# A change to a kernel

A Trainium2 kernel in raw Bass. Each change is traced through the code before it is run; then its result is given, and at the end why.

## The inputs

From the reference program:

~~~python
D_MODEL = 1024
BATCH = 1
SEQ = 256
DEPTH = 1
CHUNK = 64
D_MIX = D_MODEL
N_GROUPS = 4
GROUP_W = D_MIX // N_GROUPS
HEAD_DIM = 64
FOX_HEADS = GROUP_W // HEAD_DIM
FOX_DH = HEAD_DIM
Q_BLOCK = 128
FOX_BIAS_INIT = 2.0
GDN_HEADS = GROUP_W // HEAD_DIM
GDN_DK = HEAD_DIM
GDN_DV = HEAD_DIM
GDN_CONV = 4
HG_HEADS = GROUP_W // HEAD_DIM
HG_DK = HEAD_DIM
HG_DV = HEAD_DIM
HG_KW = HG_HEADS * HG_DK
GLA_HEADS = GROUP_W // HEAD_DIM
GLA_DV = HEAD_DIM
GLA_DK = HEAD_DIM // 2
GLA_KW = GLA_HEADS * GLA_DK
GLA_RANK = 16
GLA_NORM = 16.0
LA_BLOCK = 16
D_FF = ((8 * D_MODEL // 3 + 255) // 256) * 256
FFN_CONV = 3
EPS = 1e-6
IN_SIZES = (
    3 * GROUP_W, FOX_HEADS,
    3 * GROUP_W, GDN_HEADS, GDN_HEADS, GROUP_W,
    HG_KW, HG_KW, GROUP_W, GROUP_W,
    2 * GLA_KW, GROUP_W, GLA_RANK, GROUP_W,
)
IN_COLS = sum(IN_SIZES)
DEPTH_2 = 2
N_A_LAYERS = DEPTH_2 // 2
N_B_LAYERS = DEPTH_2 - N_A_LAYERS
CONV_WIDTH = 3
N_HEADS = 8
HEAD_DIM_2 = D_MODEL // (2 * N_HEADS)
def setup_inputs(seed=0):
    out = dict(first_inputs(seed))
    for name, value in second_inputs(seed + 1).items():
        if name != "x":
            out[name + "_2"] = value
    return out
def setup_inputs(seed=0):
    import zlib
    import numpy as np
    out = dict(_drawn_inputs(seed))
    spreads = {}
    factors = {'fox_b_f': 67.952, 'gla_b_gk': 3.324, 'ffn_conv_b': 2.87, 'g_pre_ple_2': 4.64}
    for name, (base, spread) in spreads.items():
        noise = np.random.default_rng([zlib.crc32(name.encode()), seed]).standard_normal(out[name].shape)
        drawn = base * np.exp(spread * noise) if base else spread * noise
        out[name] = jnp.asarray(drawn.astype(out[name].dtype))
    for name, factor in factors.items():
        out[name] = (out[name] * factor).astype(out[name].dtype)
    return out
~~~

## The kernel

This version passes the check below. Parts that the changes do not touch are left out, as marked.

~~~python
import math
from contextlib import ExitStack
import numpy as np
import concourse.bass as bass
from concourse import mybir
F = mybir.dt.float32
R = mybir.dt.float32r
I32 = mybir.dt.int32
ALU = mybir.AluOpType
ACT = mybir.ActivationFunctionType
AX = mybir.AxisListType.X
P = 128
TOK = 256
TT = TOK // P
D = 1024
KC = D // P
BLK = 2048
RING = 3
# ... lines 19 to 43 left out
SMALL = 28
# ... lines 45 to 47 left out
MASK = {n: i for i, n in enumerate(MASKS)}
# ... lines 49 to 56 left out
ROW, N_ROW = {}, 0
# ... lines 58 to 97 left out
def build(nc, weights, small_in, x_in, masks_in, ident_in, channel_in, row_in, w_gk_in, p_in, table_in,
# ... lines 99 to 102 left out
    with ExitStack() as ctx:
        sems = {}
        def sem(name):
            if name not in sems:
                sems[name] = ctx.enter_context(nc.semaphore(name))
            return sems[name]
# ... lines 109 to 111 left out
        w_hi = sb("w_hi", [P, RING, BLK], R)
        w_lo = sb("w_lo", [P, RING, BLK], R)
# ... lines 114 to 119 left out
        h_hi, h_lo = h_both[:, :, 0, :], h_both[:, :, 1, :]
        last_hi, last_lo = h_last[:, :, 0, :], h_last[:, :, 1, :]
        channel = sb("channel", [P, N_PC])
        row = sb("row", [P, N_ROW])
# ... lines 124 to 171 left out
        small_t = place([SMALL, TOK])
# ... lines 173 to 213 left out
        PS = ctx.enter_context(nc.psum_tensor("PS", [P, 8, 512], F))
        sq4 = xn.rearrange("p t n -> p (t n)").rearrange("p (b n) -> p b n", b=4)
# ... lines 216 to 265 left out
        sum_1 = sq[:, 0:512]
        r_1 = xn[:, 0, 768:1024]
        r_1_col = xn[:, 1, 768:772]
# ... lines 269 to 323 left out
        hi_ready, lo_ready, block_used = sem("hi_ready"), sem("lo_ready"), sem("block_used")
        bank_summed, x_chunk = sem("bank_summed"), sem("x_chunk")
        hi_chunk, lo_chunk = sem("hi_chunk"), sem("lo_chunk")
# ... lines 327 to 343 left out
            return KC * (p + (p > 5)) + c + 1
        block = ctx.enter_context(nc.Block())
        @block.sync
# ... lines 347 to 357 stand in the diff
                sp.dma_start(raw[:, 2, part], weights[1][:, part]).then_inc(done, 16)
            sp.dma_start(ident[:, :], ident_in).then_inc(sem("ident_and_channel"), 16)
            sp.dma_start(channel[:, KC:N_PC], channel_in[:, KC:N_PC]).then_inc(sem("ident_and_channel"), 16)
            def weights_in(n):
                sp.wait_ge(lo_ready, n - RING + 1)
                sp.dma_start(raw[:, n % RING, :], weights[n - 1]).then_inc(raw_loaded[n % RING], 16)
            def weights_in_pieces(n):
                sp.wait_ge(lo_ready, n - RING + 1)
                for piece in range(3):
                    rows = slice(32 * piece, 32 * piece + 32)
                    sp.dma_start(raw[rows, n % RING, :], weights[n - 1][rows]).then_inc(sem("piece_loaded"), 16)
                    pieces[0] += 1
                    sp.wait_ge(sem("piece_loaded"), 16 * pieces[0])
                sp.dma_start(raw[96:P, n % RING, :], weights[n - 1][96:P]).then_inc(raw_loaded[n % RING], 16)
# ... lines 372 to 378 stand in the diff
                weights_in(n)
            for n in (12, 13):
                weights_in_pieces(n)
            weights_in(14)
            whole = (N_BLOCKS - RING) // RING
            with sp.Fori(5, 1 + whole) as i:
                for s in range(RING):
                    sp.wait_ge(lo_ready, RING * i + (s - RING + 1))
                    sp.dma_start(raw[:, s, :], weights[bass.ds(RING * i + (s - 1), 1)].rearrange("a p n -> (a p) n")) \
# ... lines 388 to 390 left out
            for b in range(4):
                t, half = divmod(b, 2)
                sp.wait_ge(x_chunk, 7 * KC + b + 1)
                sp.dma_start(out[t * P:(t + 1) * P, half * 512:(half + 1) * 512], by_quarter[:, b, :]).then_inc(sem("stored"), 16)
            sp.wait_ge(sem("stored"), 16 * 4)
        @block.gpsimd
        def _(pool):
            own, count = sem("pool_own"), [0]
            def link(ins):
                count[0] += 1
                ins.then_inc(own, 1)
                pool.wait_ge(own, count[0])
# ... lines 403 to 406 left out
            link(pool.memset(table, NEG))
# ... lines 408 to 428 left out
            pool.dma_start(gain_row, last_gain_in.partition_broadcast(P)).then_inc(sem("table_loaded"), 16)
        @block.tensor
        def _(pe):
            def mm(o, lhs, rhs, start=True, stop=True):
                return pe.matmul(o, lhs, rhs, start=start, stop=stop)
            def block_ready(n):
                pe.wait_ge(hi_ready, n + 1)
                pe.wait_ge(lo_ready, n + 1)
            def columns(n0, slot, bank, operand, channel_major=True, middle=(), chunks=None):
                block_ready(n0)
                a_hi, a_lo = operand
                for f in range(2):
# ... lines 441 to 443 left out
                    for k in range(KC):
                        if chunks is not None and f == 0:
                            pe.wait_ge(lo_chunk, chunks + k)
# ... lines 447 to 471 left out
            def add(o, lhs, rhs, start=False, stop=False):
                return pe.matmul(o, lhs, rhs, start=start, stop=stop, skip_group_check=True)
            def columns_by_chunk(p, n0, banks, operand):
# ... lines 475 to 479 left out
                for k, lo in order:
                    pe.wait_ge(lo_chunk if lo else hi_chunk, chunk_at(p, k) if lo else hi_at(p, k))
                    for j, bank in enumerate(banks):
# ... lines 483 to 486 left out
                        elif second:
                            pe.wait_ge(hi_ready, n0 + 2)
                        elif k == 1 and j == 0 and not lo:
                            pe.wait_ge(lo_ready, n0 + 2)
# ... lines 491 to 503 left out
            def columns_by_part(n0, bank, low_last, middle, chunks=None):
                slot = n0 % RING
                def part(w, lo, first=False, last=False):
                    for f in range(2):
                        o = PS[:, bank, f * TOK:(f + 1) * TOK]
                        for k in range(KC):
                            if chunks is not None and f == 0 and lo:
                                pe.wait_ge(lo_chunk, chunks + k)
# ... lines 512 to 517 left out
                pe.wait_ge(hi_ready, n0 + 1)
                part(w_hi, False, first=True)
                if low_last:
                    pe.wait_ge(lo_ready, n0 + 1)
# ... lines 522 to 524 left out
                else:
                    part(w_hi, True)
                    middle()
                    pe.wait_ge(lo_ready, n0 + 1)
                    part(w_lo, False, last=True).then_inc(block_used, 1)
# ... lines 530 to 554 left out
            def mean_of_x(p, bank, total, by_token=False):
                if p == 0:
                    pe.wait_ge(*once("ones_set"))
                pe.wait_ge(sem("x_sum"), p + 1)
                last = add(PS[:, bank, 0:TOK], ones[:, :], total[:, 0:TOK], True, True)
                if by_token:
                    for t in range(TT):
                        last = add(PS[:, bank, TOK + 2 * t:TOK + 2 * t + 2], total[:, t * P:(t + 1) * P], ones[:, 0:2], False, True)
                last.then_inc(sem("x_ms"), 1)
# ... lines 564 to 625 left out
            def last_layer(p, q):
                def token_major(slot, operand, k0, b, bank, first, final):
# ... lines 628 to 630 left out
                    for kk in range(2):
                        at = slice(kk * D + half * 512, kk * D + (half + 1) * 512)
                        hi, lo = (a[:, k0 + kk, tok] for a in operand)
# ... lines 634 to 656 left out
                pe.wait_ge(hi_chunk, hi_at(p + 1, 0))
# ... lines 658 to 660 left out
                pe.wait_ge(hi_chunk, hi_at(p + 1, 1))
# ... lines 662 to 667 left out
                for k in range(2):
                    pe.wait_ge(lo_chunk, chunk_at(p + 1, k))
# ... lines 670 to 672 left out
                pe.wait_ge(hi_ready, n + 2)
                for k in (2, 3):
                    pe.wait_ge(hi_chunk, hi_at(p + 1, k))
                    for b in range(4):
                        part(1, b, k, a_hi, w_hi)
                pe.wait_ge(lo_ready, n + 2)
# ... lines 679 to 681 left out
                for k in (2, 3):
                    pe.wait_ge(lo_chunk, chunk_at(p + 1, k))
# ... lines 684 to 696 left out
                pe.wait_ge(hi_chunk, hi_at(p + 1, 5))
                pe.wait_ge(lo_chunk, chunk_at(p + 1, 5))
# ... lines 699 to 701 left out
                pe.wait_ge(hi_chunk, hi_at(p + 1, KC - 1))
                pe.wait_ge(lo_chunk, chunk_at(p + 1, KC - 1))
                block_ready(n + 3)
# ... lines 705 to 729 left out
                last.then_inc(sem("gate_sums"), 1)
            def first_columns():
                def small_products(k):
# ... lines 733 to 758 stand in the diff
                small_products(KC - 2)
# ... lines 760 to 766 stand in the diff
                                        ident[0:SMALL, 0:SMALL])
                last.then_inc(sem("small_turned"), 1)
            def gk_product():
                for t in range(TT):
                    last = mm(PS[:, 2, t * P:(t + 1) * P], gk_t[:, t * P:(t + 1) * P], w_gk)
# ... lines 772 to 780 stand in the diff
                    else:
                        block_ready(n)
                    if n > 4:
# ... lines 784 to 790 stand in the diff
                        ws_hi, ws_lo = w_hi[:, slot, at:at + P], w_lo[:, slot, at:at + P]
                        o = PS[:, bank, f * TOK:(f + 1) * TOK]
                        add(o, ws_hi, h_hi[:, k, :], k == 0, False)
                        add(o, ws_hi, h_lo[:, k, :], False, False)
                        last = add(o, ws_lo, h_hi[:, k, :], False, k == KC - 1)
                    else:
                        at = slice(k * 256, (k + 1) * 256)
                        o = PS[:, bank, f * 256:(f + 1) * 256]
                        add(o, h_hi[:, k, tok], w_hi[:, slot, at], k == 0, False)
                        add(o, h_hi[:, k, tok], w_lo[:, slot, at], False, False)
# ... lines 801 to 807 stand in the diff
                    if channel_major:
                        at = k * 256 + f * P
                        return add(o, w[:, slot, at:at + P], h[:, k, :], first, final)
                    return add(o, h[:, k, f * P:(f + 1) * P], w[:, slot, k * 256:(k + 1) * 256], first, final)
# ... lines 812 to 817 stand in the diff
                    last = product(w_lo, h_hi, k, False, k == KC - 1)
                return last
            def quarter(n, q):
                project(n, q // 2, range(4 * (q % 2), 4 * (q % 2) + 4))
# ... lines 822 to 983 left out
            def la_exponents(k, part):
# ... lines 985 to 991 left out
                for t in range(TT):
                    first, second = MASK["e1"] + 2 * k, MASK["tri"] if k == 3 and t == 1 else MASK["e1"] + 2 * k + 1
# ... lines 994 to 1043 left out
            def la_out():
                src = lambda h, t: tokm[:, t, TOKM["hg_i"] if h < 4 else TOKM["gla_v"], (h % 4) * DH:(h % 4 + 1) * DH]
                o = lambda h, t: PS[:, 6 + h // 4, t * 256 + (h % 4) * DH:t * 256 + (h % 4 + 1) * DH]
                pe.wait_ge(sem("proj_bank_read0"), BLOCK_OF["hg_i"] // 2 + 1)
# ... lines 1048 to 1058 left out
                for h in range(8):
                    last = add(o(h, 1), a_top[:, la_top_unit(h), :], src(h, 0), False, True)
                last.then_inc(sem("la_out"), 1)
# ... lines 1062 to 1076 stand in the diff
            project(5, 1)
            gdn_tokens((2,), 2)
            project(6, 0)
            project(6, 1)
            gdn_channels()
            project(7, 0)
            gdn_grams()
            project(7, 1)
            project(8, 0)
# ... lines 1086 to 1191 left out
            def ffn_and_ple(layer, p, q):
# ... lines 1193 to 1217 left out
                pe.wait_ge(hi_chunk, hi_at(p + 1, 0))
# ... lines 1219 to 1221 left out
                pe.wait_ge(hi_chunk, hi_at(p + 1, 1))
# ... lines 1223 to 1227 left out
                for k in range(2):
                    pe.wait_ge(lo_chunk, chunk_at(p + 1, k))
                    last = part(0, k, range(KC), h_lo, w_hi)
                last.then_inc(block_used, 1)
                pe.wait_ge(hi_ready, n + 2)
                for k in (2, 3):
                    pe.wait_ge(hi_chunk, hi_at(p + 1, k))
                    part(1, k, range(KC), h_hi, w_hi)
                pe.wait_ge(lo_ready, n + 2)
                for k in (2, 3):
                    part(1, k, range(KC), h_hi, w_lo)
                for k in (2, 3):
                    pe.wait_ge(lo_chunk, chunk_at(p + 1, k))
                    last = part(1, k, range(KC), h_lo, w_hi)
                last.then_inc(block_used, 1)
                pe.wait_ge(hi_chunk, hi_at(p + 1, 5))
                pe.wait_ge(lo_chunk, chunk_at(p + 1, 5))
                channel_rows(n + 2, (n + 2) % RING, (h_hi, h_lo), 4, False, False, lambda c: GATE_BANK[c // 2])
                mean_of_x(p + 1, 4, sum_x)
                pe.wait_ge(hi_chunk, hi_at(p + 1, 7))
                pe.wait_ge(lo_chunk, chunk_at(p + 1, 7))
# ... lines 1249 to 1335 left out
        def _(act):
# ... lines 1337 to 1340 left out
            def link(ins):
                mark(ins)
                act.wait_ge(own, count[0])
            def split(n, slot, lap, steady=True):
                act.wait_ge(raw_loaded[slot], 16 * lap)
                if steady:
                    act.wait_ge(block_used, n - (RING - 1))
                act.activation(w_hi[:, slot, :], raw[:, slot, :], ACT.Copy).then_inc(hi_ready, 1)
# ... lines 1349 to 1351 left out
            def prepare(p, splits_between=()):
                hi = operand_of(p)[0]
                for b in range(4):
                    for c in (2 * b, 2 * b + 1):
                        if p:
                            act.wait_ge(x_chunk, KC * (p - 1) + c + 1)
                        act.activation(hi[:, c, :], x[:, c, :], ACT.Identity, scale=ch(PREP[p], c)).then_inc(hi_chunk, 1)
                    act.activation(sq4[:, b, :], flat(x[:, 2 * b:2 * b + 2, :]), ACT.Square).then_inc(sem("x_squares"), 1)
                    for n in splits_between[b:b + 1]:
                        ahead(n)
            def prepare_led(p, query=lambda c: None):
                hi, row = operand_of(p)[0], KC * (p - 1)
                def high(c, updates):
                    act.wait_ge(x_chunk, row + updates)
                    act.activation(hi[:, c, :], x[:, c, :], ACT.Identity, scale=ch(PREP[p], c)).then_inc(hi_chunk, 1)
                def square(b, updates):
                    act.wait_ge(x_chunk, row + updates)
                    act.activation(sq4[:, b, :], flat(x[:, 2 * b:2 * b + 2, :]), ACT.Square).then_inc(sem("x_squares"), 1)
                high(2, 1)
                high(3, 2)
                square(1, 2)
                high(4, 4)
                square(0, 5)
# ... lines 1375 to 1377 left out
                square(2, 6)
# ... lines 1379 to 1382 left out
                high(7, 8)
                square(3, 8)
                query(5)
# ... lines 1386 to 1391 stand in the diff
                        act.wait_ge(raw_loaded[1], 16)
                    quarter = slice(b * BLK // 4, (b + 1) * BLK // 4)
                    act.activation(w_hi[:, 1, quarter], raw[:, 1, quarter], ACT.Copy) \
                        .then_inc(sem("quarter_hi") if b < 3 else hi_ready, 1)
                    for c in (2 * b, 2 * b + 1):
                        act.activation(h_hi[:, c, :], x[:, c, :], ACT.Identity, scale=ch(PREP[0], c)).then_inc(hi_chunk, 1)
# ... lines 1398 to 1408 stand in the diff
                at = 0
                for part in parts:
                    n = part.shape[1]
                    mark(act.activation(part, PS[:, bank, at:at + n], ACT.Ln, scale=1.0 / D, bias=eps[:, :]))
                    at += n
                act.wait_ge(own, count[0])
                if squared is not None:
                    mark(act.activation(squared, dst, ACT.Exp, scale=-1.0))
                    act.wait_ge(own, count[0])
                for part in parts:
                    ins = act.activation(part, part, ACT.Exp, scale=-0.5)
                ins.then_inc(sem("x_rstd"), 1)
# ... lines 1421 to 1432 left out
            def gate_half(n, half):
# ... lines 1434 to 1437 left out
                act.activation(w_hi[:, n % RING, part], raw[:, n % RING, part], ACT.Copy) \
                    .then_inc(hi_ready if half else sem("proj_by_act"), 1)
            def prepare_gate(p, n):
                hi = operand_of(p)[0]
                def high(c):
                    act.wait_ge(x_chunk, KC * (p - 1) + c + 1)
                    act.activation(hi[:, c, :], x[:, c, :], ACT.Identity, scale=ch(PREP[p], c)).then_inc(hi_chunk, 1)
                def square(b):
                    act.wait_ge(x_chunk, KC * (p - 1) + 2 * b + 2)
                    act.activation(sq4[:, b, :], flat(x[:, 2 * b:2 * b + 2, :]), ACT.Square).then_inc(sem("x_squares"), 1)
# ... lines 1448 to 1460 left out
            def squares_of_y(u, q, n_used):
                act.wait_ge(bank_summed, bank_sum(u, 1))
                act.activation(sq4[:, 3, 0:TOK], PS[:, 3, 0:TOK], ACT.Square).then_inc(sem("y_squares"), 1)
                for b in range(3):
                    act.wait_ge(bank_summed, bank_sum(u, b + 2))
                    act.activation(sq4[:, b, :], PS[:, b, :], ACT.Square).then_inc(sem("y_squares"), 1)
                act.wait_ge(block_used, n_used)
                act.activation(sq4[:, 3, TOK:512], PS[:, 3, TOK:512], ACT.Square).then_inc(sem("y_squares"), 1)
            def squares_and_operand(u, q, n_used, layer):
                act.wait_ge(bank_summed, bank_sum(u, 1))
                act.activation(sq4[:, 3, 0:TOK], PS[:, 3, 0:TOK], ACT.Square).then_inc(sem("y_squares"), 1)
                act.wait_ge(sem("parts_added"), low_base(1 + layer) + WIDE)
                act.activation(first_x, x[:, 0, :], ACT.Identity, scale=ch(PREP[u + 1]))
                for b in range(3):
                    act.wait_ge(bank_summed, bank_sum(u, b + 2))
                    act.activation(sq4[:, b, :], PS[:, b, :], ACT.Square).then_inc(sem("y_squares"), 1)
# ... lines 1477 to 1482 left out
                act.activation(sq4[:, 3, TOK:512], PS[:, 3, TOK:512], ACT.Square).then_inc(sem("y_squares"), 1)
# ... lines 1484 to 1488 left out
            def rstd_y(q):
                act.wait_ge(sem("y_ms"), q + 1)
                link(act.activation(r_y, PS[:, POST_BANK[q], 0:TOK], ACT.Ln, scale=1.0 / D, bias=eps[:, :]))
                act.activation(r_y, r_y, ACT.Exp, scale=-0.5).then_inc(sem("y_rstd"), 1)
            def mixed_hi(banks):
                for b in banks:
# ... lines 1495 to 1505 stand in the diff
                act.wait_ge(block_used, n + 1)
                for t in range(TT):
                    ins = act.activation(tokm[:, t, TOKM[MIX_ORDER[n]], :], PS[:, 4 + n % 2, t * GROUP:(t + 1) * GROUP],
                                         ACT.Copy, scale=r_1_col[:, 2 * t:2 * t + 1])
# ... lines 1510 to 1526 stand in the diff
                link(act.activation(gate_l, gate_z, ACT.Abs))
                link(act.activation(gate_l, gate_l, ACT.Exp, scale=-1.0))
# ... lines 1529 to 1543 left out
            def log_sigmoid(dst, k):
                s = sq[:, (k - 1) * 512:(k - 1) * 512 + dst.shape[1] * dst.shape[2]].rearrange("p (t n) -> p t n", t=TT)
                link(act.activation(s, dst, ACT.Abs))
                link(act.activation(s, s, ACT.Exp, scale=-1.0))
                act.activation(s, s, ACT.Ln, bias=1.0).then_inc(sem("logits_ln"), 1)
            def gdn_silu_qk():
                act.wait_ge(sem("gdn_taps"), 2)
                v = flat(chm[:, 0:4, :])
                act.activation(v, v, ACT.Silu).then_inc(sem("gdn_convolved"), 1)
            def silu_v_and_queries():
                act.wait_ge(sem("gdn_taps"), 3)
                v = flat(chm[:, 4:6, :])
                act.activation(v, v, ACT.Silu).then_inc(sem("gdn_convolved"), 1)
                act.wait_ge(sem("proj_bank_read0"), BLOCK_OF["hg_q"] // 2 + 1)
                v = flat(chm[:, 6:8, :])
                act.activation(v, v, ACT.Silu).then_inc(sem("queries_silu"), 1)
                act.preload_act_table_set(TABLES)
            def gdn_squares():
                act.wait_ge(sem("gdn_token_major"), 1)
                act.wait_ge(sem("gk_read"), 1)
                act.activation(sq, PS[:, 0:2, :].rearrange("p b n -> p (b n)"), ACT.Square).then_inc(once("gdn_squares")[0], 1)
# ... lines 1565 to 1573 left out
            def gdn_grams():
                act.wait_ge(*once("decay_logs"))
                act.activation(flat(dec_t), PS[:, 2, :], ACT.Exp).then_inc(once("decay")[0], 1)
# ... lines 1577 to 1579 left out
            def gdn_cx(lv):
                act.wait_ge(sem("cx"), lv + 1)
                act.activation(flat(y_gd), PS[:, 2, 0:8 * HALF], ACT.Copy).then_inc(sem("cx_copied"), 1)
# ... lines 1583 to 1614 left out
            def fox_turn():
                act.wait_ge(sem("fox_turned"), 1)
                act.activation(flat(fq_t), PS[:, 6, :], ACT.Copy, scale=ch("fox_qn"))
                act.activation(flat(fk_t), PS[:, 7, :], ACT.Copy, scale=ch("fox_kn")).then_inc(once("fox_copied")[0], 1)
# ... lines 1619 to 1637 left out
            def la_turn_keys():
                act.wait_ge(sem("hg_keys_turned"), 1)
                act.activation(flat(chm[:, 9:11, :]), PS[:, 2, :], ACT.Copy).then_inc(sem("la_keys"), 1)
# ... lines 1641 to 1656 left out
            def la_diagonals():
                act.wait_ge(sem("pairs_read"), 7)
                act.activation(a_la[0:CHUNK, :, 0:CHUNK], a_packed[0:CHUNK, :, :], ACT.Copy)
# ... lines 1660 to 1665 stand in the diff
            block_hi(4)
            gdn_last_tap(1, 2)
            block_hi(5)
# ... lines 1669 to 1876 left out
            def last_products(q):
                z = (s_gate, hidden, y_gate, y_up)
                def gate_sigmoid(b):
                    act.wait_ge(bank_summed, bank_sum(7, b + 1))
                    at = TOK + 2 * (b // 2)
                    act.activation(flat(z[b]), PS[:, LAST_GATE_BANK[b], :], ACT.Sigmoid, scale=r_x[:, at:at + 1]).then_inc(sem("gate_sigmoid"), 1)
                def square(b):
                    act.wait_ge(sem("ple_product"), 5 + b + 1)
                    act.activation(sq4[:, b, :], by_quarter[:, b, :], ACT.Square, accum_out=sum_of_squares[:, b:b + 1]) \
                        .then_inc(sem("y_squares"), 1)
# ... lines 1887 to 1904 left out
            def product_squares(b):
                act.wait_ge(sem("ple_product"), b + 1)
                act.activation(sq4[:, b, :], flat(prod[:, 2 * b:2 * b + 2, :]), ACT.Square).then_inc(sem("y_squares"), 1)
            ffn_and_ple(0, 3, 1)
            def query_hi(c):
                act.activation(h_hi[:, c, :], x[:, c, :], ACT.Identity, scale=ch("pre_mix1", c)).then_inc(sem("query_hi"), 1)
# ... lines 1911 to 1921 left out
            def copy_weights(h):
# ... lines 1923 to 1926 left out
                act.activation(flat(at_wt[:, h % 4, :, :]), PS[:, bank, 0:384], ACT.Copy).then_inc(sem("att_copied"), 1)
# ... lines 1928 to 1934 left out
            def head_squares(j):
                act.wait_ge(sem("heads_out"), j + 1)
                act.activation(head_sq[:, j % 2, 0, :], PS[:, (2, 2, 5, 4)[j], :], ACT.Square)
                act.activation(sq4[:, j, :], PS[:, (2, 2, 5, 4)[j], :], ACT.Square).then_inc(sem("head_squares"), 1)
# ... lines 1939 to 2008 left out
        def _(dve):
# ... lines 2010 to 2015 left out
            def link(ins):
                mark(ins)
                settle()
# ... lines 2019 to 2022 left out
            def split(n, slot):
                dve.wait_ge(hi_ready, n + 1)
                tt(w_lo[:, slot, :], raw[:, slot, :], w_hi[:, slot, :].bitcast(F), ALU.subtract).then_inc(lo_ready, 1)
# ... lines 2026 to 2029 left out
            def chunk_lo(p, c):
                hi, lo = operand_of(p)
                dve.wait_ge(hi_chunk, hi_at(p, c))
                stt(lo[:, c, :], x[:, c, :], ch(PREP[p], c), hi[:, c, :].bitcast(F), ALU.mult, ALU.subtract) \
                    .then_inc(lo_chunk, 1)
            def sum_of_three(p, dst):
                dve.wait_ge(sem("x_squares"), 4 * p + 2)
                link(tt(dst, sq4[:, 0, :], sq4[:, 1, :], ALU.add))
                dve.wait_ge(sem("x_squares"), 4 * p + 3)
                link(tt(dst, dst, sq4[:, 2, :], ALU.add))
            def sum_of_last(p, dst):
                dve.wait_ge(sem("x_squares"), 4 * p + 4)
                mark(tt(dst, dst, sq4[:, 3, :], ALU.add))
            def fold_sum(dst):
                settle()
                tt(dst[:, 0:TOK], dst[:, 0:TOK], dst[:, TOK:512], ALU.add).then_inc(sem("x_sum"), 1)
            def fold_rounded(dst):
# ... lines 2047 to 2049 left out
                link(tt(near, near, far, ALU.add))
# ... lines 2051 to 2056 left out
            for b in range(4):
# ... lines 2058 to 2060 left out
                else:
                    dve.wait_ge(hi_ready, 2)
                tt(w_lo[:, 1, quarter], raw[:, 1, quarter], w_hi[:, 1, quarter].bitcast(F), ALU.subtract) \
                    .then_inc(sem("quarter_lo") if b < 3 else lo_ready, 1)
                chunk_lo(0, 2 * b)
                chunk_lo(0, 2 * b + 1)
                if b == 1:
# ... lines 2068 to 2091 stand in the diff
                dve.wait_ge(*once("gates_exp"))
                mark(stt(lf, gate_z[:, :, 0:4], 0.0, gate_l[:, :, 0:4], ALU.min, ALU.subtract))
                mark(stt(gd, gate_z[:, :, 4:8], 0.0, gate_l[:, :, 4:8], ALU.max, ALU.add))
# ... lines 2095 to 2114 left out
            def gk_logs():
# ... lines 2116 to 2118 left out
                link(stt(la[:, :, 2, :], la[:, :, 2, :], 0.0, s, ALU.min, ALU.subtract))
# ... lines 2120 to 2123 left out
                signal(sem("gk_read"), 1)
            def gdn_scale(s, n):
                dve.wait_ge(block_used, n + 1)
# ... lines 2127 to 2133 stand in the diff
                        dst = chm[:, 2 * s + f, d:TOK]
                        mark(stt(dst, PS[:, bank_of_block(n), f * TOK:(f + 1) * TOK - d], ch("gdn_conv", (3 - d) * 6 + 2 * s + f),
                                 dst, ALU.mult, ALU.add))
# ... lines 2137 to 2139 left out
            def hg_queries():
                n = BLOCK_OF["hg_q"]
                dve.wait_ge(block_used, n + 1)
                tt(chm[:, 6:8, :], pair(bank_of_block(n)), units(r_1, 2), ALU.mult).then_inc(sem(f"proj_bank_read{n % 2}"), 1)
            def gla_queries_and_keys():
                n = BLOCK_OF["gla_qk"]
                dve.wait_ge(block_used, n + 1)
                stt(chm[:, 8, :], PS[:, 4 + n % 2, 0:TOK], 32.0 ** -0.5, r_1, ALU.mult, ALU.mult)
                tt(chm[:, 11, :], PS[:, 4 + n % 2, TOK:512], r_1, ALU.mult).then_inc(sem(f"proj_bank_read{n % 2}"), 1)
# ... lines 2149 to 2152 left out
            def gdn_norms():
                dve.wait_ge(*once("gdn_rstd"))
                link(ts(stat[:, 8:16], stat[:, 8:16], DH ** -0.5, None, ALU.mult))
# ... lines 2156 to 2196 left out
            def gdn_xcx(lv):
                flat = lambda v: v.rearrange("p u n -> p (u n)")
                if lv < 4:
                    dve.wait_ge(sem("xcx"), lv + 1)
                    tt(flat(inv), flat(inv), PS[:, 0, 0:8 * HALF], ALU.subtract).then_inc(sem("inv_ready"), 1)
                    dve.wait_ge(sem("inv_ready"), lv + 2)
                    dve.transpose(flat(inv_t), flat(inv)).then_inc(sem("inv_t_ready"), 1)
# ... lines 2204 to 2262 left out
            def gate_gains(first, n):
                dve.wait_ge(sem("gates_silu"), 1 if first == 0 else 2)
# ... lines 2265 to 2324 left out
            def la_all():
# ... lines 2326 to 2354 left out
                for lv in range(8):
# ... lines 2356 to 2368 left out
                    if lv == 6:
                        gate_gains(0, 2)
                        gdn_gate()
                        block_lo(16)
            def block_lo(n):
                split(n, n % RING)
            def half_lo(n, half):
                dve.wait_ge(hi_ready, n + 1)
                part = slice(half * BLK // 2, (half + 1) * BLK // 2)
                ins = tt(w_lo[:, n % RING, part], raw[:, n % RING, part], w_hi[:, n % RING, part].bitcast(F), ALU.subtract)
# ... lines 2379 to 2385 stand in the diff
            gates()
            gate_parts()
            gk_logs()
            gdn_scale(1, 2)
            block_lo(4)
# ... lines 2391 to 2393 left out
            block_lo(5)
# ... lines 2395 to 2397 left out
            block_lo(6)
            gdn_norms()
            block_lo(7)
            block_lo(8)
# ... lines 2402 to 2404 left out
            block_lo(9)
            for lv in range(5):
                if lv < 4:
                    gdn_next_block(lv)
                if lv == 4:
                    gla_queries_and_keys()
                    block_lo(11)
# ... lines 2412 to 2476 left out
            def add_post(u, q, y, banks_first=False, between=None):
# ... lines 2478 to 2488 left out
                lo = (lambda c: chunk_lo(u + 1, c)) if u < 7 else (lambda c: None)
# ... lines 2490 to 2536 left out
            def led_chunks(u, q, y, scale, update):
                scaled, hi = sem("y_scaled"), operand_of(u + 1)[0]
                def early(c, gain, prepared):
                    dve.wait_ge(scaled, T_PARTS * q + c + 1)
                    stt(hi[:, c, :], y_scaled[0][:, c, :], gain, prepared, ALU.mult, ALU.add).then_inc(hi_chunk, 1)
                def lo(c, updates=0):
# ... lines 2543 to 2580 left out
            def gate_half(n, half):
                if half:
                    dve.wait_ge(hi_ready, n + 1)
# ... lines 2584 to 2587 left out
                if half:
                    ins.then_inc(lo_ready, 1)
            def add_before_gate(u, q, n):
# ... lines 2591 to 2600 left out
                def early(c, gain, prepared):
                    dve.wait_ge(scaled, T_PARTS * q + c + 1)
                    stt(operand_of(u + 1)[0][:, c, :], y_scaled[0][:, c, :], gain, prepared, ALU.mult, ALU.add).then_inc(hi_chunk, 1)
# ... lines 2604 to 2767 left out
            def ffn_and_ple(layer, p, q):
# ... lines 2769 to 2788 left out
                row = p + 1
# ... lines 2790 to 3074 left out
def kernel(**inputs):
# ... lines 3076 to 3078 left out
    row = np.concatenate([a["fox_b_f"][0], a["gdn_dt_bias"][0], a["gdn_a_log"][0],
# ... lines 3080 to 3095 left out
~~~

## The check

Each version is built for the chip and then run in the instruction-level simulator with its race detector on. The run must end, and the outputs must be finite and agree with the reference within bounds. A version can fail by a data race, a semaphore race, a deadlock, NaN or inf, wrong values, a read of memory that it has not written, or a refusal by the build. The simulator fills memory that was never written with NaN and refuses most reads of bytes that still belong to an earlier tile.

## Change 1, to the kernel above

~~~diff
--- before.py
+++ after.py
@@ -347,11 +347,10 @@
         def _(sp):
             sp.dma_start(channel[:, 0:KC], channel_in[:, 0:KC]).then_inc(sem("gains_loaded"), 16)
             for b in range(4):
-                sp.dma_start(x[:, 2 * b:2 * b + 2, :], x_in[:, 2 * b:2 * b + 2, :]).then_inc(sem(f"x_loaded{b}"), 16)
                 quarter = slice(b * BLK // 4, (b + 1) * BLK // 4)
                 sp.dma_start(raw[:, 1, quarter], weights[0][:, quarter]) \
                     .then_inc(sem(f"x_loaded{b}") if b < 3 else raw_loaded[1], 16)
-                if b == 0:
+                if b == 1:
                     sp.dma_start(raw[:, 0, 0:KC * SMALL], small_in).then_inc(raw_loaded[0], 16)
             for half, done in enumerate((sem("half_loaded"), raw_loaded[2])):
                 part = slice(half * BLK // 2, (half + 1) * BLK // 2)
@@ -372,7 +371,7 @@
             pieces = [0]
             sp.dma_start(w_gk, w_gk_in).then_inc(sem("ident_and_channel"), 16)
             weights_in(3)
-            sp.dma_start(row[:, :], row_in.partition_broadcast(P)).then_inc(sem("mix_inputs"), 16)
+            sp.dma_start(row[:, :], row_in.partition_broadcast(P)).then_inc(sem("ident_and_channel"), 16)
             sp.dma_start(masks, masks_in).then_inc(sem("mix_inputs"), 16)
             weights_in(4)
             for n in range(5, 12):
@@ -733,26 +732,29 @@
                     if k == 0:
                         block_ready(0)
                     at = slice(k * SMALL, (k + 1) * SMALL)
-                    o = PS[0:SMALL, 7, 0:TOK]
+                    o = PS[0:SMALL, 3, 0:TOK]
                     add(o, w_hi[:, 0, at], h_hi[:, k, :], k == 0)
                     add(o, w_lo[:, 0, at], h_hi[:, k, :])
                     last = add(o, w_hi[:, 0, at], h_lo[:, k, :], False, k == KC - 1)
                     if k == KC - 1:
                         last.then_inc(block_used, 1)
                 for k in range(KC):
-                    if k % 2 == 0 and k < 6:
-                        pe.wait_ge(sem("quarter_lo"), k // 2 + 1)
-                    for lo in range(2):
-                        pe.wait_ge(lo_chunk if lo else hi_chunk, k + 1)
-                        if k == 6 and lo == 0:
-                            block_ready(1)
-                        a = h_lo if lo else h_hi
+                    pe.wait_ge(hi_chunk, k + 1)
+                    if k == 6:
+                        pe.wait_ge(hi_ready, 2)
+                    def products(w, a, first=False, final=False):
                         for f in range(2):
                             at = slice(k * 256 + f * P, k * 256 + (f + 1) * P)
-                            o = PS[:, 5, f * TOK:(f + 1) * TOK]
-                            last = add(o, w_hi[:, 1, at], a[:, k, :], k == 0 and f == 0 and lo == 0, k == KC - 1 and lo == 1)
-                            if lo == 0:
-                                add(o, w_lo[:, 1, at], a[:, k, :])
+                            ins = add(PS[:, 5, f * TOK:(f + 1) * TOK], w[:, 1, at], a[:, k, :], first and f == 0, final)
+                        return ins
+                    products(w_hi, h_hi, k == 0)
+                    if k == 6:
+                        pe.wait_ge(lo_ready, 2)
+                    elif k % 2 == 0:
+                        pe.wait_ge(sem("quarter_lo"), k // 2 + 1)
+                    products(w_lo, h_hi)
+                    pe.wait_ge(lo_chunk, k + 1)
+                    last = products(w_hi, h_lo, False, k == KC - 1)
                     if k >= 2 and k < KC - 1:
                         small_products(k - 2)
                 small_products(KC - 3)
@@ -760,7 +762,7 @@
                 small_products(KC - 1)
                 last.then_inc(block_used, 1)
             def turn_small():
-                pe.wait_ge(sem("ident_and_channel"), 48)
+                pe.wait_ge(sem("ident_and_channel"), 64)
                 pe.wait_ge(sem("proj_bank_read0"), 1)
                 for t in range(TT):
                     last = pe.transpose(PS[:, 1, t * SMALL:(t + 1) * SMALL], small_t[:, t * P:(t + 1) * P],
@@ -772,9 +774,9 @@
                 last.then_inc(sem("gk_projected"), 1)
             def exact(name):
                 return level_masks[:, MASK[name], :]
-            def project(n, f, ks=range(KC)):
+            def project(n, f, ks=range(KC), between=None):
                 slot, bank = n % RING, bank_of_block(n)
-                low_last = n == 2 or 4 <= n <= 7
+                low_last = 2 <= n <= 7
                 if f == 0 and ks[0] == 0:
                     if low_last:
                         pe.wait_ge(hi_ready, n + 1)
@@ -784,7 +786,7 @@
                         pe.wait_ge(sem(f"proj_bank_read{n % 2}"), {5: 1, 6: 2}.get(n, n // 2))
                 tok = slice(f * P, (f + 1) * P)
                 if low_last:
-                    last = project_by_part(n, f, slot, bank)
+                    last = project_by_part(n, f, slot, bank, between)
                 for k in () if low_last else ks:
                     if MIX_ORDER[n] in CHANNEL_MAJOR:
                         at = k * 256 + f * P
@@ -801,7 +803,7 @@
                         last = add(o, h_lo[:, k, tok], w_hi[:, slot, at], False, k == KC - 1)
                 if f == 1 and ks[-1] == KC - 1:
                     last.then_inc(block_used, 1)
-            def project_by_part(n, f, slot, bank):
+            def project_by_part(n, f, slot, bank, between):
                 channel_major = MIX_ORDER[n] in CHANNEL_MAJOR
                 o = PS[:, bank, f * TOK:(f + 1) * TOK]
                 def product(w, h, k, first, final):
@@ -812,6 +814,8 @@
                 for k in range(KC):
                     product(w_hi, h_hi, k, k == 0, False)
                     product(w_hi, h_lo, k, False, False)
+                    if between is not None and k == 3:
+                        between()
                 if f == 0:
                     pe.wait_ge(lo_ready, n + 1)
                 for k in range(KC):
@@ -1062,15 +1066,14 @@
             pe.wait_ge(*once("zeros"))
             keep_busy(13, 4)
             first_columns()
-            mean_of_x(0, 6, sum_1, True)
             project(2, 0)
+            project(2, 1, between=lambda: mean_of_x(0, 6, sum_1, True))
+            project(3, 0)
             turn_small()
             gk_product()
-            project(2, 1)
-            project(3, 0)
             project(3, 1)
+            project(4, 0)
             gates()
-            project(4, 0)
             project(4, 1)
             project(5, 0)
             gdn_tokens((0, 1), 1)
@@ -1386,6 +1389,8 @@
                 query(6)
                 query(7)
             def first_chunks():
+                def square(b):
+                    act.activation(sq4[:, b, :], flat(x[:, 2 * b:2 * b + 2, :]), ACT.Square).then_inc(sem("x_squares"), 1)
                 for b in range(4):
                     act.wait_ge(sem(f"x_loaded{b}"), 32 if b < 3 else 16)
                     if b == 3:
@@ -1398,11 +1403,14 @@
                     if b == 1:
                         act.wait_ge(raw_loaded[0], 16)
                         act.activation(w_hi[:, 0, 0:KC * SMALL], raw[:, 0, 0:KC * SMALL], ACT.Copy).then_inc(hi_ready, 1)
-                    act.activation(sq4[:, b, :], flat(x[:, 2 * b:2 * b + 2, :]), ACT.Square).then_inc(sem("x_squares"), 1)
+                square(0)
+                square(1)
                 act.wait_ge(sem("half_loaded"), 16)
                 act.activation(w_hi[:, 2, 0:BLK // 2], raw[:, 2, 0:BLK // 2], ACT.Copy).then_inc(sem("quarter_hi"), 1)
                 act.wait_ge(raw_loaded[2], 16)
                 act.activation(w_hi[:, 2, BLK // 2:BLK], raw[:, 2, BLK // 2:BLK], ACT.Copy).then_inc(hi_ready, 1)
+                square(2)
+                square(3)
             def rstd_x(p, bank, dst, squared=None):
                 act.wait_ge(sem("x_ms"), p + 1)
                 parts = dst if isinstance(dst, tuple) else (dst,)
@@ -1495,11 +1503,12 @@
                     act.wait_ge(sem("mixed_turned"), b + 1)
                     act.activation(flat(act_hi[:, 2 * b:2 * b + 2, :]), PS[:, 4 + b, :], ACT.Copy).then_inc(sem("mixed_hi"), 1)
             flat = lambda v: v.rearrange("p u n -> p (u n)")
+            for b in range(4):
+                act.dma_start(x[:, 2 * b:2 * b + 2, :], x_in[:, 2 * b:2 * b + 2, :]).then_inc(sem(f"x_loaded{b}"), 16)
             act.preload_act_table_set(TABLES)
             act.wait_ge(sem("gains_loaded"), 16)
             act.wait_ge(*once("eps_set"))
             first_chunks()
-            rstd_x(0, 6, (r_1, r_1_col))
             def block_hi(n):
                 split(n, n % RING, n // RING + 1)
             def tokens_from(n):
@@ -1510,17 +1519,17 @@
                 ins.then_inc(sem(f"proj_bank_read{n % 2}"), 1)
             def gdn_last_tap(s, n):
                 if s == 0:
-                    act.wait_ge(sem("ident_and_channel"), 48)
+                    act.wait_ge(sem("ident_and_channel"), 64)
                 act.wait_ge(sem("gdn_scaled"), s + 1)
                 for f in range(2):
                     ins = act.activation(chm[:, 2 * s + f, :], PS[:, bank_of_block(n), f * TOK:(f + 1) * TOK], ACT.Identity,
                                          scale=ch("gdn_conv", 3 * 6 + 2 * s + f))
                 ins.then_inc(sem("gdn_last_tap"), 1)
             def gates():
-                act.wait_ge(sem("mix_inputs"), 32)
                 act.wait_ge(sem("small_turned"), 1)
                 act.activation(small.rearrange("p t n -> p (t n)"), PS[:, 1, 0:TT * SMALL], ACT.Copy) \
                     .then_inc(once("small_ready")[0], 1)
+                act.wait_ge(sem("mix_inputs"), 16)
                 act.activation(level_masks[:, :, :], masks[:, 0:N_LEVEL_MASKS, :], ACT.Copy) \
                     .then_inc(once("masks_rounded")[0], 1)
                 act.wait_ge(*once("gates_z"))
@@ -1660,6 +1669,7 @@
                 act.activation(a_la[CHUNK:P, :, CHUNK:P], a_packed[CHUNK:P, :, :], ACT.Copy) \
                     .then_inc(sem("diagonals_spread"), 1)
             block_hi(3)
+            rstd_x(0, 6, (r_1, r_1_col))
             gdn_last_tap(0, 1)
             gates()
             gk_logs()
@@ -2068,24 +2078,27 @@
                     dve.wait_ge(hi_ready, 1)
                     tt(w_lo[:, 0, 0:KC * SMALL], raw[:, 0, 0:KC * SMALL], w_hi[:, 0, 0:KC * SMALL].bitcast(F), ALU.subtract) \
                         .then_inc(lo_ready, 1)
-                if b == 2:
-                    sum_of_three(0, sum_1)
-            sum_of_last(0, sum_1)
-            fold_sum(sum_1)
+            dve.wait_ge(sem("x_squares"), 2)
+            link(tt(sum_1, sq4[:, 0, :], sq4[:, 1, :], ALU.add))
             dve.wait_ge(sem("quarter_hi"), 4)
             tt(w_lo[:, 2, 0:BLK // 2], raw[:, 2, 0:BLK // 2], w_hi[:, 2, 0:BLK // 2].bitcast(F), ALU.subtract)
             dve.wait_ge(hi_ready, 3)
             tt(w_lo[:, 2, BLK // 2:BLK], raw[:, 2, BLK // 2:BLK], w_hi[:, 2, BLK // 2:BLK].bitcast(F), ALU.subtract) \
                 .then_inc(lo_ready, 1)
+            dve.wait_ge(sem("x_squares"), 3)
+            link(tt(sum_1, sum_1, sq4[:, 2, :], ALU.add))
+            sum_of_last(0, sum_1)
+            fold_sum(sum_1)
+            split(3, 3 % RING)
             dve.wait_ge(sem("x_rstd"), 1)
             dve.wait_ge(block_used, 1)
-            tt(small_t, PS[0:SMALL, 7, 0:TOK], r_1[0:SMALL, :], ALU.mult).then_inc(sem("proj_bank_read0"), 1)
+            tt(small_t, PS[0:SMALL, 3, 0:TOK], r_1[0:SMALL, :], ALU.mult).then_inc(sem("proj_bank_read0"), 1)
             def sigmoid_rest(v):
                 link(ts(v, v, 1.0, None, ALU.add))
                 dve.reciprocal(v, v)
             def gates_in():
                 dve.wait_ge(*once("small_ready"))
-                dve.wait_ge(sem("mix_inputs"), 32)
+                dve.wait_ge(sem("ident_and_channel"), 64)
                 tt(gate_z, small[:, :, 16:24], row[:, 0:8].rearrange("p (o n) -> p o n", o=1).to_broadcast([P, TT, 8]),
                    ALU.add).then_inc(once("gates_z")[0], 1)
             def gates():
@@ -2127,7 +2140,7 @@
                 tt(pair(bank_of_block(n)), pair(bank_of_block(n)), units(r_1, 2), ALU.mult).then_inc(sem("gdn_scaled"), 1)
             def gdn_taps(s, n):
                 if s == 0:
-                    dve.wait_ge(sem("ident_and_channel"), 48)
+                    dve.wait_ge(sem("ident_and_channel"), 64)
                 dve.wait_ge(sem("gdn_last_tap"), s + 1)
                 for d in range(1, 4):
                     for f in range(2):
@@ -2379,7 +2392,6 @@
                 if half:
                     ins.then_inc(lo_ready, 1)
             gdn_scale(0, 1)
-            block_lo(3)
             gates_in()
             gdn_taps(0, 1)
             gk_logits()
~~~

### Trace

1. The hunks in order.
   - SP: the x loads leave its queue; the small-weights load moves to b == 1; `row` now increments `ident_and_channel`, not `mix_inputs`.
   - PE `first_columns`: small sums move from bank 7 to bank 3; the products are reordered as hi·hi, lo·hi, hi·lo.
   - `turn_small`: waits for 64.
   - `project`: block 3 joins `low_last`; a `between` callback is added.
   - PE main order: `mean_of_x` goes inside `project(2, 1)`; `project(3, 0)` goes before `turn_small`; `project(4, 0)` goes before `gates()`.
   - ACT: squares are moved; x is loaded on its queue; `rstd_x` follows `block_hi(3)`; the `mix_inputs` wait is 16 and later; the tap wait is 64.
   - DVE: sums are moved; `split(3, ...)` is early; bank 3 is read; `gates_in` and `gdn_taps` wait for 64; `block_lo(3)` is removed.

2. x loads. Can `x_loaded{b}` at 32 be met by one load? For b = 0..2, x from ACT gives 16 and the weight quarter from SP gives 16, so 32 needs both. For b = 3, x alone gives 16, the wait is 16, and `act.wait_ge(raw_loaded[1], 16)` covers the last quarter. The Trainium skill's DMA page says only the full 16 per DMA means landed, and each wait is for the full total. The ACT DMAs precede every ACT wait, so they cannot be blocked.

3. Does `raw_loaded[0]` still work? SP issues small at b == 1 with no wait before it; ACT waits for it at b == 1. It closes.

4. `ident_and_channel`: ident, channel, w_gk and row make 4 × 16 = 64. Every printed waiter (`turn_small`, `gdn_last_tap`, `gdn_taps`, `gates_in`) asks for 64, the full total, so no subset of loads meets it. SP reaches row after `weights_in(3)`, which waits lo_ready ≥ 1, given by DVE at b == 1.

5. `mix_inputs` now totals 16, from masks alone. The ACT wait is 16. Did DVE lose its order behind the masks load? DVE `gates()` waits `gates_exp`, which ACT raises after the mask wait; the printed DVE work before that (`gates_in`, `gdn_taps`) reads row, channel and PSUM. The body of `gk_logits` is left out. A remaining wait of 32 in unprinted lines cannot be judged.

6. `first_columns`, k = 0: PE waits hi_chunk ≥ 1, then reads `w_hi[:, 1, 0:256]`. The old order came through `quarter_lo`. Is w_hi landed? ACT converts quarter 0 and then runs chunk 0, whose completion raises hi_chunk. The PSUM page calls ScalarE's queue strict FIFO and puts completion on the engine's instruction; the conversion precedes the chunk. `la_diagonals` has the same shape, one increment on the second of two writes, though that is only consistent, not proof. w_lo comes after quarter_lo ≥ 1, and h_lo after lo_chunk ≥ 1.
   - k = 3: quarter 1 was waited for at k = 2, and 512 columns hold two chunks.
   - k = 6: hi_ready ≥ 2, then lo_ready ≥ 2. Small gives 1 and the last quarter gives 2, on both counters.
   - k = 7: the last product is hi·lo with `final`.

7. Start flags in bank 5. The first f = 0 product at k = 0 clears the whole bank's bits; f = 1 does not start, so it overwrites and then adds. All 8 × 3 × 2 products are there once. The increment of block_used is on the outer `last`, since `small_products` keeps its own. Block_used 1 is small, 2 is block 1.

8. Bank 3: `o = PS[0:SMALL, 3, 0:TOK]` and the DVE read `PS[0:SMALL, 3, 0:TOK]` agree. Who else touches bank 3 before that read? Printed banks are 4 (`keep_busy`), 5 (block 1), 6 (mean), 1 (`turn_small`), 2 (`gk_product`). `bank_of_block` is left out. The waits tell something: n = 5 needs proj_bank_read1 ≥ 1 (block 1), n = 6 needs proj_bank_read0 ≥ 2 (small, block 2), n = 7 needs 3. So blocks 3 and 4, which wait for nothing, sit apart from banks 4 and 5. With `project(3, 0)` now before the read, block 3's bank must not be 3 or 6. This fits the move out of 7, but no printed line settles it. Block 4 starts after `turn_small`, which waits proj_bank_read0 ≥ 1, hence after both the small read and the bank 6 read by `rstd_x`.

9. Squares and sums. ACT issues squares 0, 1, half conversion, half conversion, 2, 3. DVE waits 2, adds `sq4[:, 0]` and `sq4[:, 1]`, does w_lo of block 2, waits 3, adds, `sum_of_last` waits 4, and `fold_sum` settles before folding. quarter_hi reaches 4 (three quarters plus a half), hi_ready 3. Does r_1 overwrite live squares? r_1 is flat 768..1023 of xn, in square 1; r_1_col is at 1792, in square 3. ACT writes them after x_ms, which follows x_sum, which follows all DVE reads of sq4. That settles it.

10. The `between` callback: in `project(2, 1)`, after k = 3, PE waits x_sum ≥ 1 and writes bank 6. Its first `add` starts, the by-token ones land on cleared bits of other columns. Bank 6 is separate from block 2's, and the `last` returned by `project_by_part` is still a product of block 2, so block_used 3 is right.

11. Deadlock, in order.
   - PE `project(2, 0)`: hi_ready 3, lo_ready 3; DVE gives that before the sums.
   - DVE x_sum needs only ACT square(3).
   - DVE `split(3, ...)` needs hi_ready 4. ACT `block_hi(3)` needs raw_loaded[0] ≥ 32 and block_used ≥ 1, both reached without DVE's later work. Slot 0's w_lo is free for the same reason.
   - ACT `rstd_x` needs x_ms, from PE in `project(2, 1)`.
   - PE `project(3, 0)` needs hi_ready 4 and lo_ready 4, the latter before DVE waits x_rstd.
   - `turn_small` needs the small_t write, after x_rstd. No cycle.

12. `project(4, 0)` before PE `gates()`: it needs hi_ready 5 and lo_ready 5. ACT `block_hi(4)` follows ACT `gates()` and `gk_logs()`, fed by small_turned, `gates_z` and `gk_product`, all earlier on PE. DVE `block_lo(4)` follows `gates()`, `gate_parts()`, `gk_logs()`, `gdn_scale(1, 2)`; the last needs block_used 3. Does `gate_parts` wait for `gate_sums`, which PE now raises later? Its body is left out; the printed DVE parts (lf, gd) come from ACT results. A cycle would need an unprinted wait.

13. Between `project(4, 0)` and `project(4, 1)`, `gates()` writes a bank not printed. Each half of block 4 is a finished group, and the second half starts its own, so only a shared bank could hurt.

14. `low_last` for block 3: `project_by_part` has hi·hi and hi·lo with start at k = 0, then w_lo after lo_ready 4, and stop at k = 7. Slot 0 is 3 % 3. The sums are the same.

15. Weighing: all printed counters, orders and aliases agree, and no fault was found. The riskiest new access is DVE's read of bank 3 beside PE's earlier block 3 products. Its write order closes with `dve.wait_ge(block_used, 1)` and reuse by block 4 closes with `proj_bank_read0` ≥ 1; block 3's own bank stays unprinted. Residual risk: a bank clash first, then a cycle over `gate_sums`. A pass is forecast.

Verdict before the run: it passes the check (chance of passing: 82 in 100).

### Result

The version failed with a data race.

~~~text
RaceCondition: Single-core race (core 0)
WRITE(w_hi) without proper synchronization with prior op READ(w_hi) which is PE instruction #79, but this WRITE is only synchronized with PE instructions through #76.
Prior Instruction I-286 :  PE Matmult out=[dt.float32@PS_set+1536:[[4096, 28], [1, 256]]] in=[dt.float32r@h_store_set+2824:[[4112, 128], [1, 256]], dt.float32r@w_hi_set+140:[[6144, 128], [1, 28]]] start_tensor_calc=False stop_tensor_calc=False tile_size=(128, 32) tile_position=(0, 0) 
Current Instruction I-6463 : ACT Activation wait:S[block_used]>=1 out=[dt.float32r@w_hi_set:[[6144, 128], [1, 2048]]] in=[dt.float32@raw_set:[[6144, 128], [1, 2048]], 0, 1, 0] func=ActivationFunctionType.Copy  update:S[hi_ready]++1
~~~

## Trying a fix

ACT's whole-slot write of `w_hi` slot 0, gated by `block_used>=1`, is covered only through PE #76, while PE #79 reads offset 140 = 5 * 28: `small_products(5)`, third matmul. In `first_columns` the outer `last` is block 1's final product, issued before the small products 5, 6 and 7. So the first `block_used` is block 1's and the second is the small group's, against step 7. The old code had this order too, but `rstd_x`, waiting for `x_ms`, stood before `block_hi(3)`. Change 1 moved it behind. Block 3's conversion therefore needs count 2. A wait beside `block_hi(3)` supplies it and leaves PE's order and the other counts alone. DVE's own wait for 1 before bank 3 is covered by `x_rstd`; `split(3, ...)` is covered by `hi_ready`.

~~~diff
--- before.py
+++ after.py
@@ -1669,4 +1669,5 @@
                 act.activation(a_la[CHUNK:P, :, CHUNK:P], a_packed[CHUNK:P, :, :], ACT.Copy) \
                     .then_inc(sem("diagonals_spread"), 1)
+            act.wait_ge(block_used, 2)
             block_hi(3)
             rstd_x(0, 6, (r_1, r_1_col))
~~~

Count 2 is raised by the last matmul of `small_products(KC - 1)`, after every slot 0 read, so ACT's write and then DVE's `w_lo` write are ordered. PE reaches it with only `first_chunks` and DVE's chunk loop behind it, so no cycle arises, and the later increments follow on PE. What remains are faults the race may have hidden: the unprinted bank of block 3, and a left-out wait on `gate_sums`. A pass is likelier than not. Chance of passing: 81 in 100.

The patched version passed the check.

The run confirms that waiting for both first `block_used` counts orders ACT's slot 0 write, and DVE's behind it, after the small reads; the patched version was not run on a chip. The patch cures the fault. It gives up only block 3's conversion beside the last nine small matmuls, which was the race. PE also waits for `zeros` before it reaches count 2, which the fix did not name; the setter is not printed, and the run, which ended, shows no cycle through it.

## Why change 1 failed

The deciding rule is the code's placement of the increment, with the Trainium skill's TensorE page: an increment fires when its own matmul completes, and matmuls complete in program order. Before the change, `x_ms`, which PE raises after all the small matmuls, held `block_hi(3)` back through `rstd_x`. On a chip nothing orders the write either, so weights can be overwritten before they are read; how often was not measured.

The trace in hindsight. Step 7 went wrong: "Block_used 1 is small, 2 is block 1." It took the source order of the two `then_inc` lines for completion order.

Step 11 then asked of `block_hi(3)` only whether it could deadlock, and let `block_used` ≥ 1 free slot 0, adding "Slot 0's w_lo is free for the same reason". It is not: DVE's `split(3, 3 % RING)` follows through `hi_ready`, so its write to `w_lo` was unordered with the last small reads too. In the patched version the same chain orders it.

Step 15 closed DVE's bank 3 read with `dve.wait_ge(block_used, 1)`. What closes it is `dve.wait_ge(sem("x_rstd"), 1)`, through `x_ms`.

Two slips did no harm. Step 11 says that DVE gives `lo_ready` 3 "before the sums"; the add of squares 0 and 1 stands before it, and waits only for ACT's first two squares. Step 12 counts `gates_z` among what is "all earlier on PE"; DVE raises it in `gates_in`.

Asking what the moved `rstd_x(0, 6, (r_1, r_1_col))` had ordered before `block_hi(3)` would have shown the loss.

To carry over. When a wait that stood before a buffer's overwrite is moved behind it or dropped, find the instruction that each remaining count is attached to, and list which reads of the buffer are issued after it. The textual order of `then_inc` lines does not tell which count comes first.
